# A change to a kernel

A Trainium2 kernel in raw Bass. Each change is traced through the code before it is run; then its result is given, and at the end why.

## The inputs

From the reference program:

~~~python
D_MODEL = 2048
BATCH = 1
SEQ = 512
DEPTH = 1
DEC_BATCH = 8
DEC_SEQ = 16
PAST_LEN = 128
CHUNK = 64
N_PREV_CHUNKS = 8
BAND_PAST = N_PREV_CHUNKS * CHUNK
BAND = BAND_PAST + CHUNK
C_CONV = D_MODEL // 2
C_ATTN = D_MODEL - C_CONV
HEAD_DIM = 64
N_HEADS = C_ATTN // HEAD_DIM
CONV_WIDTH = 31
REL_CLIP = 256
N_KEYS = 128
N_EXPERTS = N_KEYS * N_KEYS
PEER_HEADS = 8
PEER_TOPK = 16
D_KEY = 256
D_HALF = D_KEY // 2
PEER_BLOCK = 128
N_IN = 2 * C_CONV + 3 * C_ATTN
EPS = 1e-6
kernel_name = 'hybrid_conv_bandattn_peer_stream_step'
_drawn_inputs = setup_inputs
def setup_inputs(seed: int = 0) -> dict:
    key = jax.random.key(seed)
    ks = jax.random.split(key, 24)
    f32 = jnp.float32
    def nrm(k, shape, s):
        return s * jax.random.normal(k, shape, f32)
    cache_len = min(BAND_PAST, PAST_LEN)
    return {
        'x_prompt': nrm(ks[0], (BATCH, SEQ, D_MODEL), 1.0),
        'x_sample': nrm(ks[1], (DEC_BATCH, DEC_SEQ, D_MODEL), 1.0),
        'c_prompt': nrm(ks[2], (BATCH, D_MODEL), 1.0),
        'c_sample': nrm(ks[3], (DEC_BATCH, D_MODEL), 1.0),
        'cache_conv': nrm(ks[4], (DEPTH, DEC_BATCH, CONV_WIDTH - 1, C_CONV), 0.5),
        'cache_attn_k': nrm(ks[5], (DEPTH, DEC_BATCH, cache_len, N_HEADS, HEAD_DIM), 1.0),
        'cache_attn_v': nrm(ks[6], (DEPTH, DEC_BATCH, cache_len, N_HEADS, HEAD_DIM), 1.0),
        'norm1_g': 1.0 + nrm(ks[7], (DEPTH, D_MODEL), 0.05),
        'norm2_g': 1.0 + nrm(ks[8], (DEPTH, D_MODEL), 0.05),
        'w_ada': nrm(ks[9], (DEPTH, D_MODEL, 6 * D_MODEL), 0.5 * D_MODEL ** -0.5),
        'b_ada': nrm(ks[10], (DEPTH, 6 * D_MODEL), 0.02),
        'w_in': nrm(ks[11], (DEPTH, D_MODEL, N_IN), D_MODEL ** -0.5),
        'w_dw': nrm(ks[12], (DEPTH, CONV_WIDTH, C_CONV), CONV_WIDTH ** -0.5),
        'b_dw': nrm(ks[13], (DEPTH, C_CONV), 0.02),
        'conv_ln_g': 1.0 + nrm(ks[14], (DEPTH, C_CONV), 0.05),
        'conv_ln_b': nrm(ks[15], (DEPTH, C_CONV), 0.02),
        'rel_bias_table': nrm(ks[16], (DEPTH, N_HEADS, 2 * REL_CLIP + 1), 0.3),
        'w_out': nrm(ks[17], (DEPTH, D_MODEL, D_MODEL), D_MODEL ** -0.5),
        'w_pq': nrm(ks[18], (DEPTH, D_MODEL, PEER_HEADS * D_KEY), D_MODEL ** -0.5),
        'sub_keys': nrm(ks[19], (DEPTH, 2, N_KEYS, D_HALF), D_HALF ** -0.5),
        'u_experts': nrm(ks[20], (DEPTH, N_EXPERTS, D_MODEL), D_MODEL ** -0.5),
        'v_experts': nrm(ks[21], (DEPTH, N_EXPERTS, D_MODEL), 0.5),
        'final_g': 1.0 + nrm(ks[22], (D_MODEL,), 0.05),
    }
def setup_inputs(seed=0):
    import zlib
    import numpy as np
    out = dict(_drawn_inputs(seed))
    spreads = {}
    factors = {'norm2_g': 2.868,
     'b_dw': 6.945,
     'conv_ln_g': 5.151,
     'conv_ln_b': 8.0,
     'rel_bias_table': 4.572}
    for name, (base, spread) in spreads.items():
        noise = np.random.default_rng([zlib.crc32(name.encode()), seed]).standard_normal(out[name].shape)
        drawn = base * np.exp(spread * noise) if base else spread * noise
        out[name] = __import__('jax').numpy.asarray(drawn.astype(out[name].dtype))
    for name, factor in factors.items():
        out[name] = (out[name] * factor).astype(out[name].dtype)
    return out
~~~

## The kernel

This version passes the check below. Parts that the changes do not touch are left out, as marked.

~~~python
import concourse.bass as bass
from concourse import mybir
from contextlib import ExitStack
def hybrid_encoder_step(nc, ins, outs):
    F32 = mybir.dt.float32
    U32 = mybir.dt.uint32
    ALU = mybir.AluOpType
    ACT = mybir.ActivationFunctionType
    AX = mybir.AxisListType
    P = 128
    D = 2048
    KT = D // P
    CC = 1024
    CT = CC // P
    NB, NS = 8, 16
    TP = 4
    T = TP + 1
    NP = TP * P
# ... lines 19 to 21 left out
    CTX = WID - 1
    NH, DH = 16, 64
    EXT = 640
    NPH, TOPK, NKEY = 8, 16, 128
# ... lines 26 to 28 left out
    BW = 256
    NEXP = NKEY * NKEY
    NRING = 4
# ... lines 32 to 35 left out
    TX = 2
    TY = T - TX
    NX, NY = TX * P, TY * P
    NPY = NP - NX
    PW = 512
    PAIR = 2 * P
    ctx = ExitStack()
    with ctx:
        def sem(name):
            return ctx.enter_context(nc.semaphore(name))
        R0 = ctx.enter_context(nc.sbuf_tensor("R0", [P, NRING * KT * BW], F32))
        RB = ctx.enter_context(nc.sbuf_tensor("RB", [P, 32880], F32))
        MS = ctx.enter_context(nc.sbuf_tensor("MS", [P, 3776], F32))
        PB = [ctx.enter_context(nc.psum_tensor(f"bank{i}", [P, 512], F32)) for i in range(8)]
# ... lines 50 to 56 left out
        wide = R0[:, :].rearrange("p (s k n) -> p s k n", s=NRING, k=KT // 2)
# ... lines 58 to 70 left out
        VS = misc(1280)
# ... lines 72 to 75 left out
        HY, CX, CY, KB, UB = 4096, 10240, 14336, 20480, 25600
# ... lines 77 to 79 left out
        wdw = rb(6272, CC, WID)
# ... lines 81 to 83 left out
        ccx = rb(18432, 2 * CC, 120).rearrange("p (h n) -> p h n", h=2)
        xt = [rb(KB + t * D, D) if t < TX else rb(UB + (t - TX) * D, D) for t in range(T)]
        ext = rb(24576, EXT, NH)
        hTX = rb(0, KT * NX).rearrange("p (k n) -> p k n", k=KT)
        hTY = rb(HY, KT * NY).rearrange("p (k n) -> p k n", k=KT)
# ... lines 89 to 94 left out
        catY = rb(CY, KT * NY).rearrange("p (k n) -> p k n", k=KT)
        uC = rb(17408, CC).rearrange("p (c n) -> p c n", c=CT)
        ysq = rb(18432, 2 * NT).rearrange("p (b n) -> p b n", b=2)
# ... lines 98 to 103 stand in the diff
        biasPX = rb(31744, 1024).rearrange("p (b n) -> p b n", b=4)
        vPX = rb(2304, 512).rearrange("p (b t n) -> p b t n", b=2, t=TX)
        sP = rb(HY, 2048).rearrange("p (b i n) -> p b i n", b=2, i=2)
# ... lines 107 to 110 left out
        vP = rb(HY + 4736, 2 * T * P).rearrange("p (b t n) -> p b t n", b=2, t=T)
# ... lines 112 to 116 left out
        x1 = [rb(t * D, D) if t < TX else rb(HY + (t - TX) * D, D) for t in range(T)]
        otmp = VS[:, 0:512].rearrange("p (b n) -> p b n", b=2)
        g1X, A2X, B2X, n2X = (R0[:, 8192 + i * D:8192 + (i + 1) * D] for i in range(4))
        g1Y = [rb(KB + i * D, D) for i in range(2)]
# ... lines 121 to 124 left out
        h2TY = rb(CY, KT * NY).rearrange("p (k n) -> p k n", k=KT)
        q2s = VS.rearrange("p (b n) -> p b n", b=2)
        SX = rb(CX, TX * D).rearrange("p (t r n) -> p t r n", t=TX, r=16)
        SY = rb(KB, TY * D).rearrange("p (t r n) -> p t r n", t=TY, r=16)
# ... lines 129 to 172 left out
        kvo = {}
        for kind in "kv":
            kvo[kind, 0] = outs[f"new_{kind}_prompt"].rearrange("l o (t p) h d -> (l o t) p (h d)", p=P)
            kvo[kind, 1] = outs[f"new_{kind}_sample"].rearrange("l b s h d -> (l b s) (h d)")
# ... lines 177 to 182 left out
        wv = {n: ins[n].rearrange("l (k p) n -> p (l k) n", p=P) for n in ("w_ada", "w_in", "w_out", "w_pq")}
        w_in_s = [sem(f"weights_{j}") for j in range(NRING)]
# ... lines 185 to 192 left out
        cc_T, cc_E = sem("cc_transposed"), sem("cc_copied")
        z_done, z_free, s_u = sem("z_done"), sem("z_free"), sem("u_ready")
        s_vst = [sem(f"v_stored_{i}") for i in range(4)]
# ... lines 196 to 202 stand in the diff
        s_bc = sem("biasC_saved")
        s_b = [sem(f"bias_in_{i}") for i in range(2)]
        s_bn, s_qx = sem("biasN_in"), sem("qX_ready")
# ... lines 206 to 211 left out
        s_lnv, s_lnr, s_lnx, s_cat = (sem(n) for n in ("ln_var", "ln_sqrt", "ln_x", "cat_ready"))
        s_x5, s_g1, s_sc2, s_sh2 = sem("x_again"), sem("g1_in"), sem("sc2_in"), sem("sh2_in")
        s_x5x, s_g1x, s_sc2x, s_sh2x, s_n2x = (sem(n) for n in ("first_x_again", "first_g1_in", "first_sc2_in", "first_sh2_in", "first_n2g_in"))
# ... lines 215 to 220 stand in the diff
        v_piece = [sem(f"v_rows_dense_{i}") for i in range(NV)]
        s_iota, s_row = sem("iota"), sem("iota_row_u")
        idx_rdy, dots_done, v_used = sem("idx_ready"), sem("dots"), sem("v_used")
# ... lines 224 to 228 left out
        s_x1t = [sem(f"x1_saved_{t}") for t in range(T)]
# ... lines 230 to 237 left out
        class Chain:
# ... lines 239 to 245 left out
            def link(self, ins):
                self.mark(ins)
                self.sync()
# ... lines 249 to 263 left out
        def _(sp):
            def load(name, j, col):
                sp.dma_start(ring[:, j], wv[name][:, :, bass.ds(col, BW)]).then_inc(w_in_s[j], 16)
            for n in range(NM1):
                m, half = divmod(n, 2)
                if n >= NRING:
                    sp.wait_ge(mod_done, n - 3)
                sp.dma_start(wide[:, n % 4], wv["w_ada"][:, half * 8:half * 8 + 8, m * PW:(m + 1) * PW]).then_inc(w_in_s[n % 4], 16)
# ... lines 272 to 282 left out
            with sp.Fori(0, 3) as i:
                for b in range(2):
                    beside(i, b, True)
                    sp.wait_ge(z_done, i * 4 + (2 * b + 2))
                    load("w_in", b, i * BW + (BW + b * CC))
            beside(3, 0, True)
            sp.wait_ge(z_done, 14)
            load("w_in", 0, 2 * CC)
            beside(3, 1, False)
            sp.wait_ge(z_done, 16)
            load("w_in", 1, 2 * CC + BW)
            for j in range(2, 4):
                sp.wait_ge(mod_done, NM - 3 + j)
                load("w_in", j, 2 * CC + j * BW)
            for j in range(NRING):
                sp.wait_ge(z_done, 16 + 2 * (j + 1))
                load("w_in", j, 4 * CC + j * BW)
            for j in range(NRING):
                sp.wait_ge(z_done, 24 + 2 * (j + 1))
                load("w_in", j, 3 * CC + j * BW)
# ... lines 303 to 309 left out
            for j in range(2):
                sp.wait_ge(z_done, 32 + 2 * (j + 1))
                load("w_out", j, j * BW)
# ... lines 313 to 315 left out
            for j in range(2, 8):
                sp.wait_ge(o_done, 2 * (j - 1))
                load("w_out", j % 2, j * BW)
            def load_pq(m):
                sp.dma_start(ring[:, m % 2], wv["w_pq"][:, :, m * BW:(m + 1) * BW]).then_inc(w_q[m % 2], 16)
            for m in range(NPH):
                if m < 2:
                    sp.wait_ge(o_done, 14 + 2 * m)
# ... lines 324 to 354 stand in the diff
                sp.dma_start(kC, kcache[:, :, hp * P:(hp + 1) * P]).then_inc(s_kc, 16)
            def values(hp):
                pb, cs = hp % 2, slice(hp * P, (hp + 1) * P)
                if hp >= 2:
                    sp.wait_ge(pv_done, NH + 2 * (hp - 1))
# ... lines 360 to 371 stand in the diff
                if h >= 2:
                    sp.wait_ge(mx_ready, NH + h - 1)
                sp.dma_start(biasP[:, b], rows(ext_d, [[EXT - 1, P]], 512, h * P * EXT + 127)).then_inc(s_b[b], 16)
# ... lines 375 to 379 left out
            def spread(dst, chunk, s):
                sp.dma_start(dst[0], rows(mod_d, [[0, P]], D, chunk * D)).then_inc(s, 16)
                for b in range(NB):
                    sp.dma_start(dst[1][NS * b:NS * b + NS], rows(mod_d, [[0, NS]], D, (1 + b) * 6 * D + chunk * D)).then_inc(s, 16)
            sp.wait_ge(pv_done, 2 * NH)
            for t in range(TX, TP):
                sp.dma_start(x1[t], xp[t]).then_inc(s_x5, 16)
            sp.dma_start(x1[TP], xs).then_inc(s_x5, 16)
# ... lines 388 to 416 stand in the diff
            sp.wait_ge(s_se, 32)
            for t in range(TX, T):
                sp.dma_start(S_d[t], SY[:, t - TX]).then_inc(s_Ss, 16)
            sp.wait_ge(s_Ss, 16 * TY)
            sp.dma_start(Sc, S_d[TX]).then_inc(s_Sin, 16)
            def finals():
# ... lines 423 to 427 left out
                sp.dma_start(x1r[2], x1_d[TP]).then_inc(s_fin2, 16)
# ... lines 429 to 456 left out
            sp.wait_ge(s_yst, 16 * T)
        @block.gpsimd
        def _(pool):
# ... lines 460 to 474 left out
            pool.memset(mean_w, 1.0 / CC).then_inc(s_const, 1)
# ... lines 476 to 483 left out
            dma(xt[TP], xs).then_inc(s_x, 16)
# ... lines 485 to 502 left out
            for v in range(4 * TX):
                j, t = divmod(v, TX)
                pool.wait_ge(z_free, 2 + 24 + v + 1)
                dma(kvo["v", 0][t][:, j * BW:(j + 1) * BW], vst[:, v % 4]).then_inc(s_vst[v % 4], 16)
            def rows_stored(i):
# ... lines 508 to 514 left out
                else:
                    dma(kvo["k", 0][i - 2], ost[:, i % 2]).then_inc(s_ost[i % 2], 16)
            for i in range(4):
                pool.wait_ge(s_vst[i], 16 * 2)
            pool.wait_ge(z_done, 40)
            pool.wait_ge(mod_saved, 16)
            def first_values(hp):
# ... lines 522 to 524 left out
                dma(vPX[:, pb], kvo["v", 0].rearrange("t p n -> p t n")[:, 0:TX, cs]).then_inc(s_vx[pb], 16)
# ... lines 526 to 535 left out
            for t in range(TX):
                dma(x1[t], xp[t]).then_inc(s_x5x, 16)
            for j, cols in ((5, slice(0, 6 * BW)), (7, slice(6 * BW, D))):
                for t in range(TX):
                    pool.wait_ge(o_free, 4 + 2 * j + t + 1)
                    dma(x1_d[t][:, cols], x1[t][:, cols]).then_inc(s_x1t[t], 16)
            pool.wait_ge(s_h2E, 4 * TX)
            pool.iota(iota_u, pattern=[[1, TOPK]], base=0, channel_multiplier=0).then_inc(s_iota, 1)
            def gather(dst, table, T_, c, signal):
                pool.sem_inc(pool_passed, 1)
                pool.indirect_dma_start(dst, None, table,
                                        bass.IndirectOffsetOnAxis(ap=expert[T_ % 2][:, c:c + 1], axis=0)).then_inc(signal, 16)
            pool.wait_ge(s_h2, TX)
            for g in range(NG):
                if g == TX * NPH:
                    pool.wait_ge(s_se, 4 * NPH)
                    pool.iota(iota_row.bitcast(U32), pattern=[[1, NKEY]], base=0, channel_multiplier=0).then_inc(s_row, 1)
                pool.wait_ge(idx_rdy, g + 1)
                for s in range(TOPK):
# ... lines 555 to 557 left out
                    gather(ux[n % NU], u_tab, g // NPH, (g % NPH) * TOPK + s, u_in[n % NU])
            for p in range(NPH * TOPK):
# ... lines 560 to 563 left out
                gather(ux[p % NU], v_tab, TP, p, v_in[p % NU])
            pool.wait_ge(s_cso, 16)
            pool.wait_ge(s_ost[0], 16 * 2)
# ... lines 567 to 573 stand in the diff
            def tr(out, in_, k):
                return pe.transpose(out, in_, ident[0:k, 0:k])
            pe.wait_ge(s_const, 1)
# ... lines 577 to 589 left out
            def modulate(n, b, slot):
                pe.wait_ge(mod_free, n + 1)
                for k in range(KT):
                    g = k % 4
                    m = pe.matmul(PB[4 + b][32 * g:32 * g + NCND, 0:BW], cT[:, k, :],
                                  ring[:, slot, k, :], start=(k < 4), stop=(k >= KT - 4))
                m.then_inc(mod_done, 1)
            for n in range(NM1):
                m, half = divmod(n, 2)
                pe.wait_ge(w_in_s[n % 4], 16 * (n // 4 + 1))
                if half == 0 and m >= 4:
# ... lines 601 to 610 left out
            pe.wait_ge(s_xn, T)
            for g in range(KT + 4):
                if g >= 4:
                    pe.wait_ge(xT_act, g - 3)
                for i in range(4):
                    src = xt[i][:, g * P:(g + 1) * P] if g < KT else xt[TP][:, (4 * (g - KT) + i) * P:][:, 0:P]
# ... lines 617 to 627 left out
            def project(srcs, weights, par, signal):
# ... lines 629 to 633 left out
                m.then_inc(signal, 1)
            pe.wait_ge(cc_E, 4)
            with pe.Fori(0, 4) as i:
                for b in range(2):
                    pe.wait_ge(w_in_s[b], i * 16 + 16 * 5)
                    for c in range(2):
                        pe.wait_ge(z_free, i * 4 + (2 * b + c + 1))
                        project((hTX, hTY), ring[:, b, :, c * P:(c + 1) * P], c, z_done)
                        for a in range(2 * c, 2 * c + 2):
                            pe.wait_ge(w_in_s[2 + a % 2], i * 64 + 16 * (5 + 2 * b + a // 2))
                            modulate(i * 8 + (NM1 + 4 * b + a), a, 2 + a % 2)
            loaded = [8, 8, 20, 20]
            def weights_in(j):
                loaded[j] += 1
                pe.wait_ge(w_in_s[j], 16 * loaded[j])
            def columns(n0, src, blocks):
                for m in range(blocks):
                    j = m % 4 if src is hTX else m % 2
                    weights_in(j)
                    for c in range(2):
                        n = n0 + 2 * m + c
                        pe.wait_ge(z_free, n + 1)
                        project((src,), ring[:, j, :, c * P:(c + 1) * P], n % 2, z_done)
            def values_part(n0, src, m, tiles):
                j = m % 4 if src is hTX else m % 2
                weights_in(j)
                for t in range(tiles):
                    n = n0 + m * tiles + t
                    pe.wait_ge(z_free, n + 1)
                    for k in range(KT):
                        m_ = pe.matmul(PB[2 * (n % 2)][:, 0:BW], src[:, k, t * P:(t + 1) * P], ring[:, j, k, :],
                                       start=(k == 0), stop=(k == KT - 1))
                    m_.then_inc(z_done, 1)
            def channel_sum(bank, src, wait, used):
# ... lines 668 to 686 left out
            def rows_out(i):
                if i >= 1:
                    pe.wait_ge(s_oE, i)
                for c in range(CT):
                    src = (uP[:, c, NP:NP + CTX] if i == 0 else uC[:, c] if i == 1
# ... lines 692 to 698 left out
            pe.wait_ge(z_free, 2 + 40)
# ... lines 700 to 735 left out
            def project_out(v0, j, src, tiles):
                weights_in(j % 2)
                for t in range(tiles):
                    v = v0 + j * tiles + t
                    pe.wait_ge(o_free, v + 1)
                    for k in range(KT):
                        m = pe.matmul(PB[v % 4][:, 0:BW], src[:, k, t * P:(t + 1) * P], ring[:, j % 2, k, :],
                                      start=(k == 0), stop=(k == KT - 1))
                    m.then_inc(o_done, 1)
# ... lines 745 to 751 left out
            def key_scores(G, n, tiles):
                b = n % 2
                pe.wait_ge(q_read, 16 * G + n + 1)
                if n >= 2:
                    pe.wait_ge(s_se, 16 * G + n - 1)
                for t in range(tiles):
                    m = pe.matmul(PB[4 + 2 * b][:, t * P:(t + 1) * P], q2s[:, b, t * P:(t + 1) * P], skT[:, n % 2],
                                  start=True, stop=True)
                m.then_inc(s_s, 1)
            def key_queries(G, src, tiles):
                for n in range(16):
                    m, c = divmod(n, 2)
                    if c == 0:
                        pe.wait_ge(w_q[m % 2], 16 * (4 * G + m // 2 + 1))
                    if n >= 2:
                        pe.wait_ge(q_read, 16 * G + n - 1)
                    project((src,), ring[:, m % 2, :, c * P:(c + 1) * P], n % 2, q_done)
                    if n >= 1:
                        if n != 2:
                            key_scores(G, n - 1, tiles)
                        if n == 1:
                            key_scores(G, 1, tiles)
                key_scores(G, 15, tiles)
            pe.wait_ge(s_cat, CT)
            pe.wait_ge(pv_read, NH)
            for j in range(8):
                project_out(0, j, catX, TX)
            pe.wait_ge(o_free, 4 + 16)
            pe.wait_ge(s_sq, T + TX)
            for t in range(TX):
                turn_h2(t, x1[t])
            pe.wait_ge(s_h2E, 4 * TX)
# ... lines 784 to 801 stand in the diff
                        pe.wait_ge(pt_read, NH + 2 * hp - 2)
                for s in range(NB):
                    t = tr(PB[3 + s // 4][:, (s % 4) * P:(s % 4 + 1) * P], kC[:, s], P)
                t.then_inc(kct_T, 1)
            def scores(h):
                hp, b = divmod(h, 2)
                r = slice(DH * b, DH * b + DH)
                q, k = catY[r, CT + hp], kT[r, hp]
# ... lines 810 to 831 left out
            def weigh(h):
                hp, b = divmod(h, 2)
                pb = hp % 2
                r = vc = slice(DH * b, DH * b + DH)
# ... lines 836 to 849 left out
            for h in range(NH + 2):
# ... lines 851 to 853 left out
                        pair_keys((h + 1) // 2)
                if h >= 2:
                    weigh(h - 2)
# ... lines 857 to 865 stand in the diff
                if t == TX + 2:
# ... lines 867 to 873 stand in the diff
                    pe.wait_ge(s_se, 32)
                for o, src in enumerate((first, second, weight)):
                    m = tr(PB[4 + t % 2][:, o * P:(o + 1) * P], src[t], P)
# ... lines 877 to 887 left out
            def dense(pair):
                pe.wait_ge(w_read, 64 * (pair + 1))
                for i in range(NKEY):
                    slot, landed = v_slot(pair, i)
                    pe.wait_ge(v_piece[slot], landed)
                    for h in range(2):
                        for q in range(4):
                            x = pe.matmul(PB[4 * h + q][:, :], W[:, i, h * P:(h + 1) * P],
                                          vring[slot][:, q * PW:(q + 1) * PW], start=(i == 0), stop=(i == NKEY - 1))
# ... lines 897 to 906 left out
        def _(act):
# ... lines 908 to 910 left out
            act.wait_ge(s_x, 16 * T)
            for t in range(T):
# ... lines 913 to 919 left out
            for k in range(KT):
                act.wait_ge(xT_done, k + 1)
                A(hTX[:, k], PB[k % 4][:, 0:NX], ACT.Identity, scale=A1T[:, k, 0:1], bias=modT[:, k, 0:1])
                A(hTY[:, k, 0:NPY], PB[k % 4][:, NX:NP], ACT.Identity, scale=A1T[:, k, 0:1],
                  bias=modT[:, k, 0:1]).then_inc(xT_act, 1)
            act.sem_inc(z_free, 2)
            for n in range(16):
                i, kind, c = n // 4, n // 2 % 2, n // 4 * 2 + n % 2
                pa, pb = PB[2 * (n % 2)], PB[2 * (n % 2) + 1]
                act.wait_ge(z_done, n + 1)
                if kind == 0:
                    A(uP[:, c, CTX:CTX + NX], pa[:, 0:NX], ACT.Copy)
                    A(uP[:, c, CTX + NX:], pb[:, 0:NPY], ACT.Copy)
                    A(uS[:, c, :, CTX:], pb[:, NPY:NY].rearrange("p (b s) -> p b s", s=NS), ACT.Copy).then_inc(z_free, 1)
                else:
                    if c >= 2:
                        act.wait_ge(s_u, c - 1)
                    A(sig[:, c % 2, 0:NX], pa[:, 0:NX], ACT.Sigmoid)
# ... lines 938 to 944 stand in the diff
                    act.wait_ge(stored[v % 4], 16 * used)
                A(vst[:, v % 4], PB[2 * (n % 2)][:, 0:BW], ACT.Copy).then_inc(z_free, 1)
            act.wait_ge(mod_saved, 16)
# ... lines 948 to 950 left out
            for c in range(CT):
                m = A(uC[:, c].rearrange("p (b s) -> p b s", s=NS), uS[:, c, :, CTX:], ACT.Copy)
            m.then_inc(s_uc, 1)
            for v in range(4):
                keep_values(24 + v, v, s_vst, 0)
# ... lines 956 to 962 left out
            for v in range(4, 8):
                keep_values(24 + v, v, s_vst, 1)
            for c in range(CT):
                act.wait_ge(s_lnx, c + 1)
                for dst, part_ in ((catX[:, c], conv_out[:, c, 0:NX]), (catY[:, c], conv_out[:, c, NX:NT])):
                    m = A(dst, part_, ACT.Silu, scale=prmT[:, 24 + c:25 + c], bias=prmT[:, 32 + c:33 + c])
# ... lines 969 to 972 left out
            def keep_rows(i):
# ... lines 974 to 980 left out
                A(ost[0:n, i % 2, 512:1024], PB[7][0:n, :], ACT.Copy).then_inc(s_oE, 1)
            act.wait_ge(s_uc, 1)
            def first_exp(h):
# ... lines 984 to 986 left out
                A(sPX[:, b, 1], sPX[:, b, 1], ACT.Exp, scale=-1.0, bias=nmax[:, b, 1:2], accum_out=esum[:, b, 1:2]).then_inc(ex_ready, 1)
            def first_copy(h):
# ... lines 989 to 992 left out
                A(pTX[:, b], PB[2 + b][:, 0:384], ACT.Copy).then_inc(pt_read, 1)
            def first_out(h):
# ... lines 995 to 997 left out
                A(catX[r, CT + hp], PB[4 + b][r, 0:NX], ACT.Copy).then_inc(pv_read, 1)
# ... lines 999 to 1007 left out
            def row_squares(t, x, ready):
                act.wait_ge(o_free, ready)
                for c in range(4):
                    if t >= 1:
                        act.wait_ge(s_sq, T + t)
                    m = A(PB[4 + c][:, :], x[:, c * 512:(c + 1) * 512], ACT.Square, accum_out=part[:, t, c:c + 1])
                m.then_inc(s_sq, 1)
                act.wait_ge(s_v1, t + 2)
                A(rs[:, t:t + 1], tmpa[:, t:t + 1], ACT.Sqrt).then_inc(s_r1, 1)
            def keep_h2T(t, dst, at):
                for q in range(4):
                    act.wait_ge(s_h2T, 4 * t + q + 1)
                    A(dst[:, 4 * q:4 * q + 4, at * P:(at + 1) * P],
                      PB[4 * (t % 2) + q][:, :].rearrange("p (k n) -> p k n", k=4), ACT.Copy).then_inc(s_h2E, 1)
            def keep_scores(G, n, dst, tiles):
                b = n % 2
                act.wait_ge(s_s, 16 * G + n + 1)
                A(dst[:, 0:tiles, n], PB[4 + 2 * b][:, 0:tiles * P].rearrange("p (t n) -> p t n", t=tiles), ACT.Copy).then_inc(s_se, 1)
            def keep_queries(G, dst, tiles):
                for n in range(16):
# ... lines 1028 to 1034 stand in the diff
            for t in range(TX):
                row_squares(t, x1[t], 4 + 14 + t + 1)
            for t in range(TX):
                keep_h2T(t, h2TX, t)
            keep_queries(0, SX, TX)
            for c in range(CT):
                keep_columns(40 + c, catY[:, CT + c], -DH ** -0.5)
            for c in range(CT):
# ... lines 1043 to 1050 stand in the diff
                A(pT[:, 0:512], PB[3][:, :], ACT.Copy)
                A(pT[:, 512:1024], PB[4][:, :], ACT.Copy)
                A(pT[:, 1024:1152], PB[5][:, 0:P], ACT.Copy).then_inc(pt_read, 1)
            def head_out(h):
                hp, b = divmod(h, 2)
                r = slice(DH * b, DH * b + DH)
                act.wait_ge(pv_done, NH + h + 1)
                A(catY[r, CT + hp, 0:NPY], PB[6][r, 0:NPY], ACT.Copy)
                A(catY[r, CT + hp, NPY:NY], PB[7][r, 0:P], ACT.Copy).then_inc(pv_read, 1)
            for h in range(-1, NH + 2):
                if h % 2 == 1 and h + 1 < NH:
# ... lines 1062 to 1070 left out
                    A(kCT[:, hp % 2, 0:4, :], PB[3][:, :].rearrange("p (s n) -> p s n", s=4), ACT.Copy)
                    A(kCT[:, hp % 2, 4:8, :], PB[4][:, :].rearrange("p (s n) -> p s n", s=4), ACT.Copy).then_inc(kct_E, 1)
                if 0 <= h < NH:
                    b = h % 2
                    act.wait_ge(mx_ready, NH + h + 1)
                    for i in range(2):
                        s = sP[:, b, i, 128 - P * i:512]
                        A(s, s, ACT.Exp, scale=-1.0, bias=nmax[:, b, i:i + 1], accum_out=esum[:, b, i:i + 1])
                    A(sS[:, b], sS[:, b], ACT.Exp, scale=-1.0, bias=nmax[:, b, 2:3], accum_out=esum[:, b, 2:3]).then_inc(ex_ready, 1)
                if 1 <= h <= NH:
                    copy_pT(h - 1)
# ... lines 1082 to 1088 stand in the diff
            def gate_exp(t):
                act.wait_ge(sub_rdy, t + 1)
                A(weight[t], weight[t], ACT.Exp).then_inc(exp_rdy, 1)
# ... lines 1092 to 1094 left out
            def copy_turned(t):
                act.wait_ge(tr_done, t + 1)
                A(turned[t % 2], PB[4 + t % 2][:, 0:3 * P].rearrange("p (o t) -> p o t", o=3), ACT.Copy).then_inc(tr_read, 1)
            def keep_W(t):
                for q in range(P // 4):
                    n = t * (P // 4) + q
                    at = (t % 2) * P + 4 * q
                    act.wait_ge(oh_used, n + 1)
                    A(W[:, :, at:at + 4], PB[n % 4][:, :].rearrange("p (t i) -> p i t", t=4), ACT.Copy).then_inc(w_read, 1)
# ... lines 1104 to 1118 left out
            act.wait_ge(s_h2s, 16 * TY)
            act.wait_ge(s_Ss, 16 * TY)
# ... lines 1121 to 1141 left out
        def _(dve):
            ch = Chain(dve, s_dve)
            V = nc.vector
            STT, TT, TS, CP = V.scalar_tensor_tensor, V.tensor_tensor, V.tensor_scalar, V.tensor_copy
# ... lines 1146 to 1150 left out
            dve.sem_inc(mod_free, 4)
            dve.sem_inc(o_free, 4)
# ... lines 1153 to 1181 left out
            dve.wait_ge(s_sq, T)
            ch.link(TS(tmpa, ssq, 1.0 / D, EPS, ALU.mult, ALU.add))
            dve.sem_inc(s_v1, 1)
# ... lines 1185 to 1187 left out
            for t in range(T):
                TS(xt[t], xt[t], rs[:, t:t + 1], None, ALU.mult).then_inc(s_xn, 1)
# ... lines 1190 to 1193 left out
            STT(out=A1T[:, :, 0:9], in0=modT[:, KT:, 0:9], scalar=1.0,
                in1=prmT[:, 0:KT].unsqueeze(2).to_broadcast([P, KT, 9]), op0=ALU.add, op1=ALU.mult).then_inc(s_A1, 1)
            dve.wait_ge(s_A1, 1)
            for g in range(4):
                dve.wait_ge(xT_done, KT + g + 1)
                for i in range(4):
                    k = 4 * g + i
                    o = hTY[:, k, NPY:NY].rearrange("p (b s) -> p b s", s=NS)
                    src = PB[(KT + g) % 4][:, i * P:(i + 1) * P].rearrange("p (b s) -> p b s", s=NS)
# ... lines 1203 to 1217 left out
            def gated(c):
                dve.wait_ge(z_free, 2 + c // 2 * 4 + 2 + c % 2 + 1)
                TT(uP[:, c, CTX:], uP[:, c, CTX:], sig[:, c % 2, 0:NP], ALU.mult)
                TT(uS[:, c, :, CTX:], uS[:, c, :, CTX:], sig[:, c % 2, NP:NT].rearrange("p (b s) -> p b s", s=NS),
                   ALU.mult).then_inc(s_u, 1)
# ... lines 1223 to 1259 left out
            dve.sem_inc(s_conv, 1)
            dve.wait_ge(s_mean, 1)
            for c in range(CT):
                TT(conv_out[:, c, 0:NP], conv_out[:, c, 0:NP], PB[4][:, :], ALU.subtract)
                TT(conv_out[:, c, NP:NT], conv_out[:, c, NP:NT], PB[5][:, 0:P], ALU.subtract).then_inc(s_xc, 1)
# ... lines 1265 to 1268 left out
            dve.sem_inc(s_lnv, 1)
# ... lines 1270 to 1272 left out
            for c in range(CT):
                TT(conv_out[:, c], conv_out[:, c], r, ALU.mult).then_inc(s_lnx, 1)
# ... lines 1275 to 1279 left out
            def first_max(h):
# ... lines 1281 to 1286 left out
                TTR(sPX[:, b, 1], PB[b][:, 0:256], biasPX[:, h % 4], 1.0, 3e38, ALU.add, ALU.min, nmax[:, b, 1:2]).then_inc(mx_ready, 1)
            def first_norm(h):
# ... lines 1289 to 1292 left out
                TS(sPX[:, b, 1], sPX[:, b, 1], esum[:, b, 1:2], None, ALU.mult).then_inc(p_ready, 1)
# ... lines 1294 to 1300 left out
            def residual(v, j, x, g):
                dve.wait_ge(o_done, v + 1)
                at = slice(j * BW, (j + 1) * BW)
                ch.link(TT(otmp[:, v % 2], PB[v % 4][:, 0:BW], g[:, at], ALU.mult))
                TT(x[:, at], x[:, at], otmp[:, v % 2], ALU.add).then_inc(o_free, 1)
            def norm_tile(t, scale, shift):
                x = x1[t]
                r, v, q = rs[:, t:t + 1], tmpa[:, t:t + 1], ssq[:, t:t + 1]
                dve.wait_ge(s_sq, T + t + 1)
                ch.link(V.tensor_reduce(q, part[:, t], AX.X, ALU.add))
                ch.link(TS(v, q, 1.0 / D, EPS, ALU.mult, ALU.add))
                dve.sem_inc(s_v1, 1)
# ... lines 1313 to 1317 left out
                TT(x, x, shift, ALU.add).then_inc(s_h2, 1)
            dve.wait_ge(s_x5x, 16 * TX)
            dve.wait_ge(s_g1x, 16)
            for i in range(4):
                dve.wait_ge(s_vst[i], 16 * 2)
            for v in range(8 * TX):
                j, t = divmod(v, TX)
                residual(v, j, x1[t], g1X)
                if v == 3:
                    dve.wait_ge(s_sc2x, 16)
                    dve.wait_ge(s_n2x, 16)
                    STT(out=A2X, in0=A2X, scalar=1.0, in1=n2X, op0=ALU.add, op1=ALU.mult).then_inc(s_A2, 1)
# ... lines 1330 to 1334 left out
            def settle():
                ch.sync()
                dve.sem_inc(dve_passed, 1)
            def choose(g, k):
                t, h = divmod(g, NPH)
                at = slice(h * TOPK, (h + 1) * TOPK)
# ... lines 1341 to 1348 left out
                if k == 0:
# ... lines 1350 to 1353 left out
                    dve.sem_inc(dve_passed, 1)
# ... lines 1355 to 1368 left out
                elif k == 5:
                    if h == NPH - 1 and t >= 2:
                        dve.sem_inc(S_free, 1)
# ... lines 1372 to 1388 left out
                elif k == 12:
                    if h == NPH - 1:
                        dve.sem_inc(sub_rdy, 1)
# ... lines 1392 to 1405 left out
                else:
                    CP(expert[t % 2][:, at], tef).then_inc(idx_rdy, 1)
            def weigh_picks(t, k):
# ... lines 1409 to 1418 left out
                else:
                    dve.wait_ge(gel_rdy, t + 1)
                    TT(w, w, dots[t % 2], ALU.mult).then_inc(w_rdy, 1)
# ... lines 1422 to 1433 left out
            def norm_rows(n, tiles, sums):
# ... lines 1435 to 1439 left out
                dve.sem_inc(f_v, 1)
# ... lines 1441 to 1443 left out
                for i, x in enumerate(tiles):
                    STT(out=x, in0=x, scalar=fin[:, 6 + i:7 + i], in1=fgb, op0=ALU.mult, op1=ALU.mult).then_inc(s_y, 1)
            def drain():
                dve.wait_ge(vp_used, NKEY)
                for h in range(2):
                    for q in range(4):
                        CP(kept[h][:, q * PW:(q + 1) * PW], PB[4 * h + q][:, :]).then_inc(acc_read, 1)
# ... lines 1451 to 1459 left out
            def last_pair_out():
                dve.wait_ge(vp_used, NKEY * 2)
                for h in range(2):
                    for q in range(4):
                        at = slice(q * PW, (q + 1) * PW)
# ... lines 1465 to 1504 left out
            def steps(k):
                for n in range(at_dot[0], at_dot[0] + k):
                    step(n)
                at_dot[0] += k
# ... lines 1509 to 1534 left out
            def head_norm(h):
                b = h % 2
                dve.wait_ge(ex_ready, NH + h + 1)
                ch.link(V.reciprocal(esum[:, b], esum[:, b]))
                for i in range(2):
                    s = sP[:, b, i, 128 - P * i:512]
                    TS(s, s, esum[:, b, i:i + 1], None, ALU.mult)
                TS(sS[:, b], sS[:, b], esum[:, b, 2:3], None, ALU.mult).then_inc(p_ready, 1)
            def pair_queries(hp):
                CP(qXd, catY[:, CT + hp, NPY:NY].rearrange("p (b s) -> p b s", s=NS)).then_inc(s_qx, 1)
# ... lines 1545 to 1550 left out
            ch.link(V.memset(qX, 0.0))
            pair_queries(0)
            for h in range(NH):
# ... lines 1554 to 1557 left out
                steps(1)
                head_norm(h)
                if h % 2:
# ... lines 1561 to 1576 stand in the diff
                norm_tile(t, A2Y[0 if t < TP else 1], B2Y[0 if t < TP else 1])
            steps(NG * TOPK - at_dot[0])
            for k in range(4):
                weigh_picks(TP, k)
            ch.link(V.memset(acc, 0.0))
            for p in range(NPH * TOPK):
                dve.wait_ge(v_in[p % NU], 16 * (p // NU + 1))
                if p == 0:
                    dve.wait_ge(w_rdy, T)
                else:
                    dve.wait_ge(v_used, p)
                STT(out=acc, in0=ux[p % NU], scalar=weight[TP][:, p:p + 1], in1=acc,
                    op0=ALU.mult, op1=ALU.add).then_inc(v_used, 1)
            first_pair_out()
            dve.wait_ge(s_fin2, 16 * (1 + NB))
            dve.wait_ge(v_used, NPH * TOPK)
            ch.link(TT(acc, acc, g2s, ALU.mult))
            ch.link(TT(x1r[2], x1r[2], acc, ALU.add))
            norm_rows(1, [x1r[2]], [acc])
            last_pair_out()
_INS = ["x_prompt", "x_sample", "c_prompt", "c_sample", "cache_conv", "cache_attn_k", "cache_attn_v", "norm1_g",
        "norm2_g", "w_ada", "b_ada", "w_in", "w_dw", "b_dw", "conv_ln_g", "conv_ln_b", "rel_bias_table", "w_out",
        "w_pq", "sub_keys", "u_experts", "v_experts", "final_g"]
# ... lines 1600 to 1603 left out
def kernel(**inputs):
# ... lines 1605 to 1610 left out
    for name in _INS:
        a = _np.ascontiguousarray(inputs[name])
        arrays[f"in_{name}"] = a
        ins[name] = nc.dram_tensor(f"in_{name}", a.shape, _mybir.dt.from_np(a.dtype), kind="ExternalInput").ap()
    for name, shape in _OUTS:
# ... lines 1616 to 1619 left out
~~~

## The check

Each version is built for the chip and then run in the instruction-level simulator with its race detector on. The run must end, and the outputs must be finite and agree with the reference within bounds. A version can fail by a data race, a semaphore race, a deadlock, NaN or inf, wrong values, a read of memory that it has not written, or a refusal by the build. The simulator fills memory that was never written with NaN and refuses most reads of bytes that still belong to an earlier tile. The race detector takes semaphore waits and drains, with what follows from them, as order. Queue order serves between TensorE's matmuls and transposes, except in the row-tile case below; on another engine it does not order a compute instruction's write after an earlier compute instruction's read, whatever the distance. It also counts as data races, when nothing orders them, two engines on one PSUM bank and 32-partition quadrant, reads included; two matmuls from different row tiles of one tiling mode into one bank and quadrant; and two Pool instructions in which different Q7 cores both read or both write the same 16 partitions, the cores being counted from each operand's start partition. A wait on an engine's compute instruction covers its earlier compute instructions. Most reads of SBUF or PSUM bytes last written under another tensor's name are refused, padding included.

## Change 1, to the kernel above

~~~diff
--- before.py
+++ after.py
@@ -98,6 +98,7 @@
         lnt = rb(19712, NT)
         sig = VS.rearrange("p (b n) -> p b n", b=2)
         vst = VS[:, 0:1024].rearrange("p (b n) -> p b n", b=4)
+        vstY = VS[:, 0:1024].rearrange("p (b n) -> p b n", b=2)
         ost = rb(29696, 2048).rearrange("p (b n) -> p b n", b=2)
         sPX = rb(0, 1024).rearrange("p (b i n) -> p b i n", b=2, i=2)
         pTX = rb(1024, 768).rearrange("p (b n) -> p b n", b=2)
@@ -196,7 +197,7 @@
         s_uc, s_oT, s_oE = sem("u_packed"), sem("out_transposed"), sem("out_copied")
         s_ost = [sem(f"first_rows_stored_{i}") for i in range(2)]
         s_osty = [sem(f"rows_stored_{i}") for i in range(2)]
-        s_vsty = [sem(f"later_v_stored_{i}") for i in range(4)]
+        s_vsty = [sem(f"later_v_stored_{i}") for i in range(2)]
         s_cso = sem("conv_cache_moved")
         s_hp = [sem(f"pair_in_{i}") for i in range(2)]
         s_kc = sem("k_cache_in")
@@ -215,6 +216,7 @@
         o_done, o_free = sem("wout_done"), sem("wout_free")
         s_h2, s_h2T, s_h2E = sem("h2_ready"), sem("h2_T"), sem("h2_copied")
         q_done, q_read, s_s, s_se = sem("q2_done"), sem("q2_read"), sem("key_scores"), sem("key_scores_read")
+        y_used = sem("later_weights_used")
         w_q = [sem(f"w_pq_{i}") for i in range(2)]
         u_in = [sem(f"u_rows_{i}") for i in range(NU)]
         v_in = [sem(f"v_rows_{i}") for i in range(NU)]
@@ -324,31 +326,28 @@
                 else:
                     sp.wait_ge(q_done, 2 * m - 2)
                 load_pq(m)
-            for m in range(12):
-                if m < 2:
-                    sp.wait_ge(q_done, 14 + 2 * m)
-                elif m < 10:
-                    sp.wait_ge(z_done, 40 + 2 * (m - 1))
-                else:
-                    sp.wait_ge(z_done, 56 + 3 * (m - 9))
-                load("w_in", m % 2, (2 + m // 4) * CC + (m % 4) * BW)
-                if 8 <= m < 11:
-                    i = m - 4
+            def load_half(n, name, at, signal):
+                if n >= 2:
+                    sp.wait_ge(y_used, n - 1)
+                sp.dma_start(wide[:, n % 2], wv[name][:, (n % 2) * 8:(n % 2) * 8 + 8, at:at + PW]).then_inc(signal[n % 2], 16)
+            def values_out(j):
+                for t in range(TY):
+                    v = j * TY + t
+                    sp.wait_ge(z_free, 2 + 56 + v + 1)
+                    dst = kvo["v", 0][TX + t] if TX + t < TP else kvo["v", 1]
+                    sp.dma_start(dst[:, j * PW:(j + 1) * PW], vstY[:, v % 2]).then_inc(s_vsty[v % 2], 16)
+            for n in range(12):
+                if n < 2:
+                    sp.wait_ge(q_done, 14 + 2 * n)
+                load_half(n, "w_in", (2 + n // 4) * CC + (n // 2 % 2) * PW, w_in_s)
+                if 8 <= n < 11:
+                    i = n - 4
                     sp.wait_ge(s_oE, i + 1)
                     sp.dma_start(kvo["k", 0][i - 2] if i < 6 else kvo["k", 1], ost[:, i % 2]).then_inc(s_osty[i % 2], 16)
-                def values_out(j):
-                    for t in range(TX, T):
-                        v = j * TY + t - TX
-                        sp.wait_ge(z_free, 2 + 56 + v + 1)
-                        dst = kvo["v", 0][t] if t < TP else kvo["v", 1]
-                        sp.dma_start(dst[:, j * BW:(j + 1) * BW], vst[:, v % 4]).then_inc(s_vsty[v % 4], 16)
-                if m >= 10:
-                    values_out(m - 10)
-            values_out(2)
-            values_out(3)
-            for j in range(2):
-                sp.wait_ge(z_done, 56 + 3 * (j + 3))
-                load("w_out", j, j * BW)
+            values_out(0)
+            for n in range(12, 14):
+                load_half(n, "w_out", 0, w_in_s)
+            values_out(1)
             def k_cache(hp):
                 if hp >= 1:
                     sp.wait_ge(kct_T, hp)
@@ -360,12 +359,13 @@
                 if hp == 0:
                     for i in range(4):
                         sp.wait_ge(s_vst[i], 16 * 2)
+                    for i in range(2):
                         sp.wait_ge(s_vsty[i], 16 * 3)
                 sp.dma_start(vP[:, pb, 0:TP], kvo["v", 0].rearrange("t p n -> p t n")[:, :, cs]).then_inc(s_hp[pb], 16)
                 sp.dma_start(vP[:, pb, TP], kvo["v", 1][:, cs]).then_inc(s_hp[pb], 16)
                 sp.dma_start(vC[:, pb], vcache[:, :, cs]).then_inc(s_hp[pb], 16)
             sp.wait_ge(s_bc, 16 * NH)
-            sp.wait_ge(z_done, 68)
+            sp.wait_ge(z_done, 62)
             k_cache(0)
             for h in range(NH):
                 hp, b = divmod(h, 2)
@@ -388,29 +388,26 @@
             spread(g1Y, 2, s_g1)
             spread(A2Y, 4, s_sc2)
             sp.dma_start(n2Y, rows(ins["norm2_g"].tensor, [[0, P]], D)).then_inc(s_n2, 16)
-            for j in range(2, 8):
-                sp.wait_ge(o_done, 16 + 3 * (j - 1))
-                load("w_out", j % 2, j * BW)
-                if j == 4:
+            for n in range(14, 20):
+                load_half(n, "w_out", (n - 12) // 2 * PW, w_in_s)
+                if n == 16:
                     sp.wait_ge(s_A2, 3)
                     sp.dma_start(B2Y[0], rows(mod_d, [[0, P]], D, 3 * D)).then_inc(s_sh2, 16)
             def x1_out(j, cols):
                 for t in range(TX, T):
                     sp.wait_ge(o_free, 4 + 16 + 3 * j + t - TX + 1)
                     sp.dma_start(x1_d[t][:, cols], x1[t][:, cols]).then_inc(s_x1t[t], 16)
-            x1_out(5, slice(0, 6 * BW))
-            for m in range(2):
-                sp.wait_ge(o_done, 16 + 21 + 3 * m)
-                load_pq(m)
-            x1_out(7, slice(6 * BW, D))
+            x1_out(2, slice(0, 3 * PW))
+            for n in range(20, 22):
+                load_half(n, "w_pq", 0, w_q)
+            x1_out(3, slice(3 * PW, D))
             for b in range(NB):
                 sp.dma_start(B2Y[1][NS * b:NS * b + NS], rows(mod_d, [[0, NS]], D, (1 + b) * 6 * D + 3 * D)).then_inc(s_sh2, 16)
             for t in range(TX, T):
                 sp.wait_ge(s_h2, t + 1)
                 sp.dma_start(h2_d[t], x1[t]).then_inc(s_h2s, 16)
-            for m in range(2, NPH):
-                sp.wait_ge(q_done, 16 + 2 * m - 2)
-                load_pq(m)
+            for n in range(22, 28):
+                load_half(n, "w_pq", (n - 20) // 2 * PW, w_q)
             sp.wait_ge(q_done, 32)
             sp.wait_ge(s_h2s, 16 * TY)
             sp.dma_start(h2c, h2_d[TX]).then_inc(s_h2in, 16)
@@ -567,7 +564,7 @@
             pool.wait_ge(s_ost[1], 16 * (NB + 1))
             pool.wait_ge(s_osty[0], 16 * 2)
             pool.wait_ge(s_osty[1], 16)
-            for i in range(4):
+            for i in range(2):
                 pool.wait_ge(s_vsty[i], 16 * 3)
         @block.tensor
         def _(pe):
@@ -784,18 +781,44 @@
             key_queries(0, h2TX, TX)
             pe.wait_ge(q_read, 16)
             pe.wait_ge(s_se, 16)
-            columns(40, hTY, 8)
+            def half_columns(src, half, c, bank):
+                for i in range(8):
+                    m = pe.matmul(PB[bank][:, 0:NY], wide[:, half, i, c * P:(c + 1) * P], src[:, 8 * half + i],
+                                  start=(half + i == 0), stop=(half + i == 8))
+                return m
+            def half_rows(src, half, t, bank):
+                for i in range(8):
+                    m = pe.matmul(PB[bank][:, :], src[:, 8 * half + i, t * P:(t + 1) * P], wide[:, half, i, :],
+                                  start=(half + i == 0), stop=(half + i == 8))
+                return m
+            for b in range(4):
+                for half in range(2):
+                    weights_in(half)
+                    for c in range(4):
+                        n = 40 + 4 * b + c
+                        if half == 0:
+                            pe.wait_ge(z_free, n - 1)
+                        m = half_columns(hTY, half, c, c)
+                        if half:
+                            m.then_inc(z_done, 1)
+                    pe.sem_inc(y_used, 1)
             for i in range(4, 7):
                 pe.wait_ge(z_free, 2 + 56)
                 rows_out(i)
-            for m in range(4):
-                values_part(56, hTY, m, TY)
+            for j in range(2):
+                for half in range(2):
+                    weights_in(half)
+                    for t in range(TY):
+                        m = half_rows(hTY, half, t, TY * j + t)
+                        if half:
+                            m.then_inc(z_done, 1)
+                    pe.sem_inc(y_used, 1)
             def pair_keys(hp):
                 b = hp % 2
                 pe.wait_ge(s_kc, 16 * (hp + 1))
                 if hp == 0:
                     pe.wait_ge(s_oE, 7)
-                    pe.wait_ge(z_free, 2 + 68)
+                    pe.wait_ge(z_free, 2 + 62)
                 else:
                     pe.wait_ge(kct_E, hp)
                     if hp >= 2:
@@ -857,9 +880,18 @@
                 if 1 <= h <= NH:
                     turn_weights(h - 1)
             pe.wait_ge(pv_read, 2 * NH)
-            for j in range(8):
-                project_out(16, j, catY, TY)
-            pe.wait_ge(o_free, 4 + 40)
+            for j in range(4):
+                for half in range(2):
+                    weights_in(half)
+                    for t in range(TY):
+                        v = j * TY + t
+                        if half == 0 and v >= 6:
+                            pe.wait_ge(o_free, 4 + 16 + v - 5)
+                        m = half_rows(catY, half, t, (v + 3) % 6)
+                        if half:
+                            m.then_inc(o_done, 1)
+                    pe.sem_inc(y_used, 1)
+            pe.wait_ge(o_free, 4 + 16 + 12)
             for t in range(TX, T):
                 if t == TX + 1:
                     pe.wait_ge(s_sq, 2 * T)
@@ -867,7 +899,20 @@
                     pe.wait_ge(s_h2E, 4 * (TX + 1))
                 turn_h2(t, x1[t])
             pe.wait_ge(s_h2E, 4 * T)
-            key_queries(1, h2TY, TY)
+            for b in range(4):
+                for half in range(2):
+                    pe.wait_ge(w_q[half], 16 * (4 + b + 1))
+                    for c in range(4):
+                        n = 4 * b + c
+                        if half == 0 and n >= 4:
+                            pe.wait_ge(q_read, 16 + n - 3)
+                        m = half_columns(h2TY, half, c, c)
+                        if half:
+                            m.then_inc(q_done, 1)
+                            if n >= 1:
+                                key_scores(1, n - 1, TY)
+                    pe.sem_inc(y_used, 1)
+            key_scores(1, 15, TY)
             def turn_picks(t):
                 pe.wait_ge(w_rdy, t + 1)
                 if t == 0:
@@ -938,7 +983,7 @@
                     A(sig[:, c % 2, NX:NT], pb[:, 0:NY], ACT.Sigmoid).then_inc(z_free, 1)
             def keep_columns(n, dst, scale=1.0):
                 act.wait_ge(z_done, n + 1)
-                A(dst, PB[2 * (n % 2)][:, 0:dst.shape[-1]], ACT.Copy, scale=scale).then_inc(z_free, 1)
+                A(dst, PB[n % 4 if n >= 40 else 2 * (n % 2)][:, 0:dst.shape[-1]], ACT.Copy, scale=scale).then_inc(z_free, 1)
             def keep_values(n, v, stored, used):
                 act.wait_ge(z_done, n + 1)
                 if used:
@@ -1028,7 +1073,8 @@
                     act.wait_ge(q_done, 16 * G + n + 1)
                     if n >= 2:
                         act.wait_ge(s_s, 16 * G + n - 1)
-                    A(q2s[:, n % 2, 0:tiles * P], PB[2 * (n % 2)][:, 0:tiles * P], ACT.Copy).then_inc(q_read, 1)
+                    bank = PB[n % 4 if G else 2 * (n % 2)]
+                    A(q2s[:, n % 2, 0:tiles * P], bank[:, 0:tiles * P], ACT.Copy).then_inc(q_read, 1)
                     if n >= 1:
                         keep_scores(G, n - 1, dst, tiles)
                 keep_scores(G, 15, dst, tiles)
@@ -1043,8 +1089,13 @@
                 keep_columns(48 + c, kT[:, c, NX:NT])
             for i in range(4, 7):
                 keep_rows(i)
-            for v in range(12):
-                keep_values(56 + v, v, s_vst if v < 4 else s_vsty, 2 if v < 4 else v // 4)
+            for i in range(4):
+                act.wait_ge(s_vst[i], 16 * 2)
+            for v in range(2 * TY):
+                act.wait_ge(z_done, 56 + v + 1)
+                if v >= 2:
+                    act.wait_ge(s_vsty[v % 2], 16 * (v // 2))
+                A(vstY[:, v % 2], PB[v][:, :], ACT.Copy).then_inc(z_free, 1)
             def copy_pT(h):
                 act.wait_ge(pt_ready, NH + h + 1)
                 act.wait_ge(pv_done, NH + h)
@@ -1082,7 +1133,7 @@
                 if h >= 2:
                     head_out(h - 2)
             for t in range(TX, T):
-                row_squares(t, x1[t], 4 + 16 + 21 + t - TX + 1)
+                row_squares(t, x1[t], 4 + 16 + 9 + t - TX + 1)
             for t in range(TX, T):
                 keep_h2T(t, h2TY, t - TX)
             keep_queries(1, SY, TY)
@@ -1561,16 +1612,20 @@
                     steps(1)
             dve.wait_ge(s_x5, 16 * TY)
             dve.wait_ge(s_g1, 16 * (1 + NB))
-            for v in range(8 * TY):
+            wtmp = VS[:, 0:1024].rearrange("p (b n) -> p b n", b=2)
+            for v in range(4 * TY):
                 j, t = divmod(v, TY)
-                residual(16 + v, j, x1[TX + t], g1Y[0 if TX + t < TP else 1])
-                if v == 3:
+                x, g, at = x1[TX + t], g1Y[0 if TX + t < TP else 1], slice(j * PW, (j + 1) * PW)
+                dve.wait_ge(o_done, 16 + v + 1)
+                ch.link(TT(wtmp[:, v % 2], PB[(v + 3) % 6][:, :], g[:, at], ALU.mult))
+                TT(x[:, at], x[:, at], wtmp[:, v % 2], ALU.add).then_inc(o_free, 1)
+                if v == 1:
                     dve.wait_ge(s_sc2, 16 * (1 + NB))
                     dve.wait_ge(s_n2, 16)
                     for b in range(2):
                         STT(out=A2Y[b], in0=A2Y[b], scalar=1.0, in1=n2Y, op0=ALU.add, op1=ALU.mult).then_inc(s_A2, 1)
-                elif v < 20:
-                    steps(1 + v % 2)
+                elif 1 < v < 10:
+                    steps(3)
             dve.wait_ge(s_A2, 3)
             for t in range(TX, T):
                 dve.wait_ge(s_sh2, 16 if t < TP else 16 * (1 + NB))
~~~

### Trace

1. The hunks in diff order:
 - `vstY`: `VS[:, 0:1024]` as two 512-wide slots.
 - `s_vsty` shrinks to two semaphores, and `y_used` is new.
 - SP: w_in, w_out and w_pq for the Y tiles come as half-K pieces `wide[:, n % 2]`, n = 0..27. V stores use `vstY`.
 - SP waits: z_done 68 becomes 62, and the s_vsty waits cover two.
 - Pool's tail waits on two s_vsty.
 - PE: `half_columns` in banks 0-3, `half_rows` in banks 0-5, `pe.sem_inc(y_used, 1)` after each half, z_free 64, w_out in banks (v+3)%6, and new key-query loops.
 - ACT: banks n%4, the V copies, and the row_squares threshold.
 - DVE: `wtmp`, 12 residuals, and fewer `steps`.

2. Shapes. `wide` has s=4, k=8 over 4·16·256 floats, so n=512. Slot 0 or 1 is 4096 floats, exactly the bytes of `ring[:, 0]` or `ring[:, 1]`. In the accumulation, half 0, i=0 gives start, and half 1, i=7 gives 8, hence stop. No other pair gives 0 or 8. A 512-wide fp32 output fills one bank. Columns: n=0..3 load q blocks 0 and 512, n=4..7 load k, and n=8..11 load v. All are correct.

3. Load counts. For Y the old code used six w_in and four w_out loads per slot. The new one uses n=0..11 (six each) and n=12..19 (four each). `weights_in` is called 6+4 times per half, so the counts agree. w_q had four loads per slot in G 0, and now waits 16·(4+b+1) for b=0..3, fed by n=20..27.

4. z_free and banks for n=40..55. Before n=44, bank 0 was last used by n=40, whose copy brings z_free to 43 = n-1. ACT reads `PB[n % 4]`, with n=40+4b+c giving c. At n=40 the banks were drained by the earlier q_read 16 and s_se 16 waits. The values phase waits for z_free 58 before the rows_out calls, and then uses banks 0-2 and 3-5 once each. ACT reads `PB[v]` after z_done 57+v. The banks written by rows_out are partly in left-out lines; its printed copy reads bank 7.

5. Is there a deadlock at the V stores? SP waits z_free 59..61 after loading 8..11. PE produces v=0..2 from loads 8 and 9. ACT at v=2 needs s_vsty[0] 16, from store v=0. Load 12 needs y_used 11, and load 13 needs 12. PE reaches 12 from loads 10 and 11 with no wait on load 12. Each slot gets three stores, matching 48. Row stores at n=8..10 need s_oE 5..7, produced after loads 0..7. No cycle appears.

6. w_out. v=0..5 use banks 3,4,5,0,1,2. For v=6, bank 3 was used by v=0, and the wait is 20+1, which is that release. At v=11 the wait is 26, the release of v=5. ACT's squares for t=2 write banks 4-7 after o_free 30, when v=0..9 are consumed. The unread v=10 and v=11 are in banks 1 and 2, so there is no conflict. `x1_out(2)` waits 27..29 and `x1_out(3)` waits 30..32, which are right. s_A2 reaches 3 at DVE v=1, before load 16 needs consuming.

7. `wtmp`. The write at v+2 follows the read at v. The `ch.link` at v+1 waits on an instruction behind that read, so a wait covers it. The last `vstY` DMA reads reach DVE through SP's s_vsty wait, s_hp and PE. Whether `steps` scratch lies in VS 512..1023 is decided by left-out lines. New steps total 8·3=24 against 28 before, so none is required earlier.

8. Key queries, second group. n=4 waits q_read 17, the copy of n=0. n=7 waits 20, the copy of n=3, which needs s_s 18, from `key_scores(1, 1)` issued at n=2. `key_scores(1, n-1)` waits q_read 16+n, given by ACT's copy of n-1. Scores use banks 4 and 6 while queries use 0-3. Score 15 follows the loop. No deadlock.

9. Weight slot reuse. The SP wait is `sp.wait_ge(y_used, n - 1)` before overwriting `wide[:, n % 2]`. At n=2 it waits for 1, PE's count after half 0 of block b=0. At n=13 it waits for 12, and at n=27 for 26. Each count names the right half, n-2. The loads n=0 and n=1 wait q_done 14 and 16, increments attached to matmuls, so those two are sound.

10. Does reaching y_used 1 mean that the matmuls of half 0 have finished reading slot 0? They are 32 matmuls, `wide[:, 0, i, c*P:(c+1)*P]`, c=0..3. In half 0 `m.then_inc(z_done, 1)` is skipped, so none carries a signal. Then `pe.sem_inc(y_used, 1)` stands alone. The Trainium skill's PSUM page says that semaphore operations are sequencer-only, that the sequencer waits only for prior instructions to be dispatched, and that an increment on a trailing nop is not completion. No drain and no wait on a matmul semaphore comes between. The z_free waits before it are for older columns, the newest in block b being n-4.

11. Does another edge close it? For n=2, SP has waited q_done 16 earlier, which precedes these matmuls, and nothing else. The weights wait at half 1 covers a DMA, not PE reads. ACT's z_done consumers do not feed y_used, and z_done is incremented only in half 1, after PE has waited on w_in_s[1]. SP may issue load 2 into slot 0 without waiting on any half-1 result. The reads of half 0 and the DMA write are therefore unordered. The old code used `z_done`/`o_done`/`q_done`, attached to the matmuls.

12. Printed use of bare increments elsewhere fits this: `settle` does `ch.sync()` before `dve.sem_inc(dve_passed, 1)`, and s_v1 follows a `ch.link`. The rule that a wait on an engine's compute instruction covers its earlier compute instructions would save this only if the bare increment were a PE datapath instruction, and the skill classes it as not.

13. Weighing. Banks, counts and progress close; the left-out bank and scratch choices carry small doubt. The first fault met is load n=2 into `wide[:, 0]` against the half-0 matmuls of block 0, present on every schedule as a missing order. The forecast is a data race in SBUF; the remaining doubt is whether a bare PE increment counts as covering earlier matmuls.

Verdict before the run: it fails with a data race (chance of passing: 33 in 100).

### Result

The version failed with a data race.

~~~text
RaceCondition: Single-core race (core 0)
WRITE(R0) without proper synchronization with prior op READ(R0) which is PE instruction #2444, but this WRITE is only synchronized with PE instructions through #2443. The current op is SDMA packets on HWDGE queue of SP (qSPDynamicHW) engines 0,1,2,3,4,5,6,7,8,9,10,11,12,13,14,15 (#102 on engine 0).
Prior Instruction I-7116 :  PE Matmult wait:S[z_free]>=39 out=[dt.float32@bank0_set:[[512, 128], [1, 384]]] in=[dt.float32@RB_set+4096:[[32880, 128], [1, 384]], dt.float32@R0_set:[[16384, 128], [1, 128]]] start_tensor_calc=True stop_tensor_calc=False tile_size=(128, 128) tile_position=(0, 0) 
Current Instruction I-295 :  SP DMACopy wait:S[later_weights_used]>=1 out=[dt.float32@R0_set:[[16384, 128], [512, 8], [1, 512]]] in=[dt.float32@in_w_in_set+2560:[[5120, 128], [655360, 8], [1, 512]]] queue=qSPDynamicHW mode=Copy oob_is_err=True cce_op=AluOpType.bypass single_packet=False ant_dge_precooked=True  update:S[weights_0]+=16
~~~

## Trying a fix

Steps 10 and 11 found it: load n=2 (I-295), waiting `later_weights_used`>=1, overwrites R0 while half-0 matmul #2444 is uncovered. All four bare `pe.sem_inc(y_used, 1)` share the slip. Half 0 needs an increment on its last matmul; half 1 already signals `z_done`, `o_done` or `q_done`.

~~~diff
--- before.py
+++ after.py
@@ -329,5 +329,15 @@
             def load_half(n, name, at, signal):
                 if n >= 2:
-                    sp.wait_ge(y_used, n - 1)
+                    b = n // 2 - 1
+                    if n % 2 == 0:
+                        sp.wait_ge(y_used, b + 1)
+                    elif b < 4:
+                        sp.wait_ge(z_done, 40 + 4 * (b + 1))
+                    elif b < 6:
+                        sp.wait_ge(z_done, 56 + 3 * (b - 3))
+                    elif b < 10:
+                        sp.wait_ge(o_done, 16 + 3 * (b - 5))
+                    else:
+                        sp.wait_ge(q_done, 16 + 4 * (b - 9))
                 sp.dma_start(wide[:, n % 2], wv[name][:, (n % 2) * 8:(n % 2) * 8 + 8, at:at + PW]).then_inc(signal[n % 2], 16)
             def values_out(j):
@@ -802,5 +812,6 @@
                         if half:
                             m.then_inc(z_done, 1)
-                    pe.sem_inc(y_used, 1)
+                    if half == 0:
+                        m.then_inc(y_used, 1)
             for i in range(4, 7):
                 pe.wait_ge(z_free, 2 + 56)
@@ -813,5 +824,6 @@
                         if half:
                             m.then_inc(z_done, 1)
-                    pe.sem_inc(y_used, 1)
+                    if half == 0:
+                        m.then_inc(y_used, 1)
             def pair_keys(hp):
                 b = hp % 2
@@ -891,5 +903,6 @@
                         if half:
                             m.then_inc(o_done, 1)
-                    pe.sem_inc(y_used, 1)
+                    if half == 0:
+                        m.then_inc(y_used, 1)
             pe.wait_ge(o_free, 4 + 16 + 12)
             for t in range(TX, T):
@@ -912,5 +925,6 @@
                             if n >= 1:
                                 key_scores(1, n - 1, TY)
-                    pe.sem_inc(y_used, 1)
+                    if half == 0:
+                        m.then_inc(y_used, 1)
             key_scores(1, 15, TY)
             def turn_picks(t):
~~~

Even loads wait for the last half-0 matmul of block n//2-1, with `y_used` running to 14. Odd loads wait for that block's last half-1 matmul: `z_done` 44 to 62, `o_done` 19 to 28, `q_done` 20 to 28. Each count comes from pieces already loaded, so no cycle appears, and no matmul carries two increments. A hidden fault in left-out bank or scratch choices remains possible; a pass is more likely. Chance of passing: 76 in 100.

The patched version passed the check.

The run confirms the patched version on this check; it was not run on a chip. The patch cures the fault and gives up no part of the change: even loads wait for the last half-0 reader, odd loads for the last half-1 reader. All four phases were patched together, so the hunks for values, w_out and w_pq are not proven alone. No further bare `pe.sem_inc` as a release of weights stands in the printed lines.

## Why change 1 failed

The rule is the Trainium skill's, in its PSUM page: the sequencer waits only for earlier instructions to be dispatched, so a bare `sem_inc`, with no wait for their completion and no drain in between, is not a completion signal. One attached to the matmul is. The replaced code waited on `z_done`, `o_done` and `q_done`, attached to matmuls. A chip would be exposed too: the DMA can overwrite weights still being read.

The trace in hindsight. The forecast was right. Steps 10 and 11 decided it, and they hold. Step 13's doubt, whether a bare PE increment covers earlier matmuls, is settled: it does not. The doubts over left-out lines, the rows_out banks in step 4 and the `steps` scratch in step 7, are not decided by this failure; the patched version keeps those lines and passes the check.

To carry over. Where an increment is to tell another engine or a DMA queue that an engine's earlier instructions have finished, as when it releases SBUF weights that matmuls read, check that it is attached to the last of them, to a later instruction that completes after them or to a drain. A bare `sem_inc` serves only where the engine has first waited for their completion or executed an explicit drain after them.
